# A change to a kernel

A Trainium2 kernel in raw Bass. Each change is traced through the code before it is run; then its result is given, and at the end why.

## The inputs

From the reference program:

~~~python
D_MODEL = 1024
BATCH = 1
SEQ = 512
DEPTH = 2
POOL_GROUPS = 4
POOL_WINDOWS = (2, 4, 8, 16)
POOL_WIDTH = 3 * D_MODEL // 8
POOL_GROUP_DIM = POOL_WIDTH // POOL_GROUPS
CONV_WIDTH = 3 * D_MODEL // 8
HEAD_DIM = 64
DIL_CONFIGS = ((128, 1), (512, 4), (2048, 16))
HEADS_PER_GROUP = 4
ATTN_HEADS = HEADS_PER_GROUP * len(DIL_CONFIGS)
ATTN_WIDTH = ATTN_HEADS * HEAD_DIM
ATTN_OUT_WIDTH = HEADS_PER_GROUP * HEAD_DIM
ROT_DIM = HEAD_DIM // 4
ROPE_THETA = 500000.0
QUERY_BLOCK = 128
N_BRANCHES = 3
IN_SPLITS = (POOL_WIDTH, CONV_WIDTH, CONV_WIDTH, CONV_WIDTH, ATTN_WIDTH, ATTN_WIDTH, ATTN_WIDTH, N_BRANCHES * D_MODEL)
IN_WIDTH = POOL_WIDTH + 3 * CONV_WIDTH + 3 * ATTN_WIDTH + N_BRANCHES * D_MODEL
MEM_LEN = 256
MEM_HEADS = 4
MEM_HEAD_DIM = D_MODEL // 8
MEM_WIDTH = MEM_HEADS * MEM_HEAD_DIM
D_FF = ((8 * D_MODEL // 3 + 127) // 128) * 128
CONV_K = 3
RMS_EPS = 1e-6
GRID_W = 64
CTX_LEN = 256
ROPE_THETA_2 = 10000.0
ROPE_FREQS = HEAD_DIM // 4
A_HEADS = 8
def setup_inputs(seed=0):
    out = dict(first_inputs(seed))
    for name, value in second_inputs(seed + 1).items():
        if name != "x":
            out[name + "_2"] = value
    return out
def setup_inputs(seed=0):
    import zlib
    import numpy as np
    out = dict(_drawn_inputs(seed))
    spreads = {}
    factors = {'b_mod_2': 2.853,
     'norm_g_2': 4.641,
     'qk_norm_a_2': 8.0,
     'diff_lambda_2': 5.485,
     'diff_subln_2': 8.0,
     'sink_c_2': 8.0,
     'rpb_d_2': 8.0}
    for name, (base, spread) in spreads.items():
        noise = np.random.default_rng([zlib.crc32(name.encode()), seed]).standard_normal(out[name].shape)
        drawn = base * np.exp(spread * noise) if base else spread * noise
        out[name] = __import__('jax').numpy.asarray(drawn.astype(out[name].dtype))
    for name, factor in factors.items():
        out[name] = (out[name] * factor).astype(out[name].dtype)
    return out
~~~

## The kernel

This version passes the check below. Parts that the changes do not touch are left out, as marked.

~~~python
from contextlib import ExitStack, contextmanager
import concourse.bass as bass
from concourse import mybir
ALU = mybir.AluOpType
ACT = mybir.ActivationFunctionType
AX = mybir.AxisListType
F32 = mybir.dt.float32
F32R = mybir.dt.float32r
I32 = mybir.dt.int32
P = 128
DEPTH = 2
D = 1024
KB = D // P
T = 512
TC = 256
# ... lines 16 to 18 left out
POOL = 3
HEADS = 4
QKV = 6
MIX_IN = 4 * POOL + 3 * QKV
FF = 2816 // P
DOWN_UNITS = -(-FF // KB)
C_BX, C_BB, C_BC, C_Q, C_K, C_V = POOL, 2 * POOL, 3 * POOL, 4 * POOL, 4 * POOL + QKV, 4 * POOL + 2 * QKV
G_MIX, G_MIXP, G_MEM, G_MEMP, G_KV, G_FFN, G_FFNP = (KB * i for i in range(7))
C_SCALE = 7 * KB
C_CONVB = C_SCALE + POOL
C_CONVF = C_CONVB + 3 * POOL
NPAR = C_CONVF + 3 * FF
SPLIT_AHEAD = 2
# ... lines 32 to 39 left out
MOD_CHUNK = 6
MOD_LAYER = MOD_CHUNK * KB
# ... lines 42 to 48 left out
DR = 14
BW = DR * HD
# ... lines 51 to 56 stand in the diff
    def __init__(self, *names):
        self.n = {name: 0 for name in names}
        self.var = {name: 0 for name in names}
    def at(self, name, more=0):
        return self.n[name] + more + self.var[name]
    def add(self, name, k=1):
        self.n[name] += k
    @contextmanager
    def loop(self, eng, count, **per):
        n0, v0 = dict(self.n), dict(self.var)
        with eng.Fori(0, count) as i:
            for name, k in per.items():
                self.var[name] = i * k + self.var[name]
            yield i
        for name in self.n:
            moved = self.n[name] - n0[name]
            assert moved == per.get(name, 0), (name, moved, per)
            self.n[name] = n0[name] + count * moved
            self.var[name] = v0[name]
def build(nc, stream, modw, crow, x, mem, params1, positions, consts, poolw, masks, ctx, params2, small2, rope2, band, rpb, out):
    with ExitStack() as stack:
        def sem(name):
            return stack.enter_context(nc.semaphore(name))
        top = [0]
        def place(name, shape, dt=F32, at=None):
            size = 1
            for s in shape[1:]:
                size *= s
            if at is None:
                at = top[0]
                top[0] += -(-size // 8) * 8
            return nc.alloc_sbuf_tensor_at(name, shape, dt, offset=base0 + 4 * at)
        base0 = -(-nc.sbuf_base // 32) * 32
        RAW = place("RAW", [P, RAW_SLOTS, D])
# ... lines 91 to 93 left out
        ONES = place("ONES", [P, P])
        COL = place("COL", [P, 16])
        at_par = top[0]
        PAR = place("PAR", [P, DEPTH, NPAR])
        PL = place("PL", [P, NPAR])
# ... lines 99 to 106 left out
        X = place("X", [P, KB, T])
        S0 = top[0]
        SCR_N = 4608
# ... lines 110 to 112 left out
        RS = place("RS", [P, TA], at=S0 + 3 * TA)
        TMP = place("TMP", [P, 2, TA], at=S0 + 4 * TA)
        Z = top[0]
        HHI = place("HHI", [P, KB, T], F32R, at=Z)
        HLO = place("HLO", [P, KB, T], F32R, at=Z + KB * T)
        HVAL = place("HVAL", [P, KB, T], at=Z + KB * T)
        Y = place("Y", [P, KB, T], at=Z)
        ZU = Z + 2 * KB * T
        U = place("U", [P, MIX_IN, T], at=ZU)
        ZB = ZU + MIX_IN * T
        BHI = place("BHI", [P, KB, T], F32R, at=ZB)
        BLO = place("BLO", [P, KB, T], F32R, at=ZB + KB * T)
        ZT = ZB + 2 * KB * T
# ... lines 126 to 129 left out
        CROW = [place(f"CROW{v}", [P, D], at=at) for v, at in enumerate((ZT - D, ZT + 3 * T + 8 + 2 * P))]
        MODW = [place(f"MODW{s}", [P, D], at=S0 + SCR_N - (2 - s) * D) for s in range(2)]
        top1 = ZT + 3 * T + 8 + 2 * P + D
        PU = place("PU", [P, 5, T + 16], at=S0)
        CB = place("CB", [P, 2, T + 2], at=S0 + 5 * (T + 16))
# ... lines 135 to 151 left out
        KV = place("KV", [P, KB, TC], at=ZB)
        VM = place("VM", [P, 2, HEADS * P], at=ZB + KB * TC)
        QM = place("QM", [P, HEADS, T], at=ZB + KB * TC + 2 * HEADS * P)
# ... lines 155 to 157 left out
        FHI = place("FHI", [P, FF, T], F32R, at=ZU)
        FLO = place("FLO", [P, FF, T], F32R, at=ZU + FF * T)
# ... lines 160 to 166 stand in the diff
        at2 = [Z]
        def place2(name, shape, dt=F32):
# ... lines 169 to 213 left out
        FLAT = PS[:].rearrange("p b n -> p (b n)")
# ... lines 215 to 320 left out
        def skewed(half):
            row = HD * (2 * HD - 1)
            return bass.AP(tensor=bias_rows.tensor, offset=(1 - half) * row + HD - 1,
# ... lines 324 to 335 stand in the diff
        val_ready, hi_ready, lo_ready = sem("val_ready"), sem("hi_ready"), sem("lo_ready")
        pooled, pool_mixed = sem("pooled"), sem("pool_mixed")
        vt_done, vt_ready, roped = sem("vt_done"), sem("vt_ready"), sem("roped")
# ... lines 339 to 342 left out
        conv_ready, silu_ready = sem("conv_ready"), sem("silu_ready")
        rows_in, in2, ctx_in = sem("rows_in"), sem("in2"), sem("ctx_in")
        modw_in = [sem(f"modw_in{s}") for s in range(2)]
        crow_in, crow_ready, mod_used = sem("crow_in"), sem("crow_ready"), sem("mod_used")
# ... lines 347 to 349 left out
        sq_summed = sem("sq_summed")
# ... lines 351 to 365 left out
        kept_high, kept_low, first_low = sem("kept_high"), sem("kept_low"), sem("first_low")
# ... lines 367 to 373 stand in the diff
        @block.sync
# ... lines 375 to 385 stand in the diff
            sp.dma_start(MASK0[:], masks[:, 0:T + 3]).then_inc(consts_in, 16)
            sp.dma_start(MASK12[:], masks[:, T + 3:T + 3 + 2 * P]).then_inc(consts_in, 16)
            sp.dma_start(MEM[:], mem).then_inc(mem_in, 16)
            def stream_in(first, last):
                with sp.Fori(first, last) as i:
                    for s in range(RAW_SLOTS):
                        sp.wait_ge(split_ready, i * RAW_SLOTS + (s + 1 - RAW_SLOTS))
# ... lines 393 to 404 left out
        def _(pool):
            for l in range(DEPTH):
                before_up = (l + 1) * UNITS_1 - DOWN_UNITS * KB - 2 * FF
                if l:
                    pool.wait_ge(mod_used, l * MOD_LAYER)
                pool.wait_ge(units_done, before_up - 2 * HEADS - KB)
# ... lines 411 to 420 stand in the diff
            def grid_bias(j):
                pool.wait_ge(grid_in, 64 * (j + 1))
                for h in range(2):
                    b = GRID_BIAS[j % 2][h].rearrange("p (d c) -> p d c", c=HD)
                    nc.gpsimd.tensor_tensor(b, b, CMASK[:].unsqueeze(1).to_broadcast([P, DR, HD]), ALU.add).then_inc(grid_ready, 1)
# ... lines 426 to 484 left out
        def _(pe):
            m = Marks(*MARKS)
            def products(out, slot, b, hi, lo, start, stop):
                nc.tensor.matmul(out, WH[:, slot, b * P:(b + 1) * P], hi, start=start, stop=False)
                nc.tensor.matmul(out, WH[:, slot, b * P:(b + 1) * P], lo, start=False, stop=False)
                return nc.tensor.matmul(out, WL[:, slot, b * P:(b + 1) * P], hi, start=False, stop=stop)
            def unit_in():
                pe.wait_ge(split_ready, m.at("units", 1))
                return m.n["units"] % SLOTS
# ... lines 494 to 521 stand in the diff
                        last = products(bank(3 * slots[0]), slots[0], k, hi[:, k, :], lo[:, k, :], k == 0, k == KB - 1)
                        if k == KB - 1:
                            unit_out(last)
                    if k >= LAG:
                        last = products(bank(3 * slots[1]), slots[1], k - LAG, hi[:, k - LAG, :], lo[:, k - LAG, :], k == LAG, k == KB + LAG - 1)
                unit_out(last)
            def keep_clock(count):
                for _ in range(count):
                    nc.tensor.matmul(bank(5, P), ONES[:], IDENT[:], start=True, stop=True)
# ... lines 531 to 538 left out
            def sum_squares(n, clock=18):
                keep_clock(clock)
                for k in range(KB):
                    m.add("sq")
                    pe.wait_ge(sq_ready, m.at("sq"))
                    for c0 in range(0, n, T):
                        c1 = min(c0 + T, n)
                        last = nc.tensor.matmul(FLAT[:, 6 * T + c0:6 * T + c1], ONES[:], SQ[:, k % 2, c0:c1], start=k == 0, stop=k == KB - 1,
                                                skip_group_check=True)
                    last.then_inc(sq_summed, 1)
# ... lines 549 to 573 left out
            def memory_sums():
                for k in range(KB):
                    m.add("sq")
# ... lines 577 to 589 stand in the diff
                    m.add("pool", 16)
# ... lines 591 to 678 left out
                for q in range(3 * KB):
# ... lines 680 to 711 left out
                    first = q // 3 % 3
# ... lines 713 to 737 left out
                m.add("mem", KB)
# ... lines 739 to 748 stand in the diff
                        last = nc.tensor.transpose(PS[:, 4 + c, hh * P:(hh + 1) * P], KV[:, HEADS + hh, c * P:(c + 1) * P], IDENT[:])
                    last.then_inc(vt_done, 1)
                m.add("vtr", 2)
                pe.wait_ge(vt_ready, m.at("vtr"))
# ... lines 753 to 769 left out
                pe.wait_ge(lo_ready, m.at("lo"))
                for _ in range(HEADS):
                    slot = unit_in()
                    set_in(slot)
                    for b in range(KB):
                        last = products(bank(3 * slot + b // 4), slot, b, OMHI[:, b % 4, :], OMLO[:, b % 4, :], b % 4 == 0, b % 4 == 3)
# ... lines 776 to 783 stand in the diff
                m.add("lo", FF)
                pe.wait_ge(lo_ready, m.at("lo"))
                pe.sem_inc(passed, 1)
                with m.loop(pe, KB // 2, units=2 * DOWN_UNITS, use0=1, use1=1):
                    for p in range(2):
                        set_in(p)
                        for k in range(FF):
                            if k % KB == 0:
                                slot = unit_in()
                            last = products(bank(3 * p), slot, k % KB, FHI[:, k, :], FLO[:, k, :], k == 0, k == FF - 1)
# ... lines 794 to 801 stand in the diff
                parts = ((bank(3 * slot), slice(0, T)), (bank(3 * slot + 1, TC), slice(T, TA)))[:2 if full else 1]
                for k in range(KB):
                    if ready:
                        m.add("lo")
                        pe.wait_ge(lo_ready, m.at("lo"))
# ... lines 807 to 813 left out
            def chunk2_pair(hi, lo, fulls):
                slots = [(m.n["units"] + x) % SLOTS for x in range(2)]
# ... lines 816 to 1095 left out
        def _(act):
            m = Marks(*MARKS)
            A = nc.scalar.activation
            def unit_wait():
                m.add("units")
                act.wait_ge(units_done, m.at("units"))
                return (m.n["units"] - 1) % SLOTS
            def split_high():
                s, d = m.n["w"] % RAW_SLOTS, m.n["w"] % SLOTS
                m.add(f"lap{s}")
                m.add("w")
                act.wait_ge(landed[s], m.at(f"lap{s}") * 16)
                if m.n["w"] > SLOTS:
                    act.wait_ge(units_done, m.at("w", -SLOTS))
                A(WH[:, d, :], RAW[:, s, :], ACT.Copy).then_inc(high_split, 1)
            def take(dst, n=T):
                p = unit_wait()
                m.add(f"use{p}")
                A(dst, PS[:, 3 * p:3 * p + 1, 0:n], ACT.Copy).then_inc(taken[p], 1)
                split_high()
# ... lines 1116 to 1119 left out
            def squares(src, n, before=None):
                for k in range(KB):
                    if before is not None:
                        before(k)
                    dst = square_slot(k)
                    src(k, dst, n)
                m.add("sqt", KB - 1)
            def squares_summed(src, n):
                for k in range(KB):
                    if k >= 2:
                        act.wait_ge(sq_summed, m.at("sum", k - 1))
                    src(k, SQ[:, k % 2, :], n)
                m.add("sum", KB)
# ... lines 1133 to 1136 left out
            def root(n, dst=None, src=None, summed=False):
                if summed:
                    act.wait_ge(sq_summed, m.at("sum"))
                else:
                    m.add("stat")
                    act.wait_ge(stat_done, m.at("stat"))
                inverse_root(RS[:, 0:n] if dst is None else dst, FLAT[:, 6 * T:6 * T + n] if src is None else src).then_inc(root_ready, 1)
# ... lines 1144 to 1149 left out
            def of_x(k, dst, n):
                m.add("x")
                act.wait_ge(x_ready, m.at("x"))
                A(dst[:, 0:n], X[:, k, :], ACT.Square, scale=D ** -0.5).then_inc(sq_ready, 1)
            def high(dst, src, sem_=None):
# ... lines 1155 to 1162 stand in the diff
                def exps(n):
                    m.add("max")
# ... lines 1165 to 1168 left out
                for n in range(count):
                    if n + 1 < count:
                        exps(n + 1)
# ... lines 1172 to 1181 stand in the diff
                    A(MEM_SQ[:, k, :], MEM[:, k, :], ACT.Square, scale=D ** -0.5).then_inc(sq_ready, 1)
                m.add("sum", KB)
            def memory_root():
                act.wait_ge(sq_summed, m.at("sum"))
# ... lines 1186 to 1204 stand in the diff
                    A(RT[:], SIN[:], ACT.Sin, scale=0.5).then_inc(sin_ready, 1)
                    A(COS[:], SIN[:], ACT.Sin).then_inc(sin_ready, 1)
# ... lines 1207 to 1225 left out
                def gate(dst, bk):
# ... lines 1227 to 1287 left out
                    if i == 2:
                        unit_passed()
# ... lines 1290 to 1301 stand in the diff
                    A(VM[:, c, :], bank(4 + c), ACT.Copy).then_inc(vt_ready, 1)
                attention(16, 2, lambda n: FLAT[:, 2 * (n % 2) * T:2 * (n % 2) * T + TC], P ** -0.5, plain_probs)
                for hh in range(HEADS):
                    m.add("otd")
                    act.wait_ge(ot_done, m.at("otd"))
                    A(OMHI[:, hh, :], bank(hh), ACT.Copy).then_inc(hi_ready, 1)
                def of_mo(k, dst, n):
# ... lines 1309 to 1313 left out
                    sq = A(dst[:, 0:n], bank(3 * p + k % 2), ACT.Square, scale=D ** -0.5)
                    sq.then_inc(taken[p] if k % 2 else sq_ready, 1)
                    if k % 2:
                        split_high()
# ... lines 1318 to 1335 stand in the diff
                        unit_wait()
# ... lines 1337 to 1343 stand in the diff
                        if k < KB - 1 or part < DOWN_UNITS - 1:
                            split_high()
                    m.add(f"use{k % 2}")
                    A(Y[:, k, :], bank(3 * (k % 2)), ACT.Copy)
                    A(dst[:, 0:n], bank(3 * (k % 2)), ACT.Square, scale=D ** -0.5).then_inc(taken[k % 2], 1)
# ... lines 1349 to 1353 left out
                squares(of_down, T)
# ... lines 1355 to 1363 stand in the diff
            def spans(full):
                return ((0, slice(0, T)), (1, slice(T, TA)))[:2 if full else 1]
            def squares_x(full, ctx_first):
                for k in range(KB):
                    if k >= 2:
                        act.wait_ge(sq_summed, m.at("sum", k - 1))
# ... lines 1370 to 1593 left out
        def _(dve):
# ... lines 1595 to 1599 left out
            STT = nc.vector.scalar_tensor_tensor
            def split_low():
                s, d = m.n["w"] % RAW_SLOTS, m.n["w"] % SLOTS
                m.add(f"lap{s}")
                m.add("w")
                dve.wait_ge(high_split, m.at("w"))
                TT(WL[:, d, :], RAW[:, s, :], WH[:, d, :].bitcast(F32), ALU.subtract).then_inc(split_ready, 1)
            def par(c):
                return PL[:, c:c + 1]
# ... lines 1609 to 1621 left out
            def y_arrived(k):
                for j in ((0, 1) if k == 1 else (k,)):
                    m.add(f"use{j % 2}")
                for p in range(2) if k == 1 else (k % 2,):
                    dve.wait_ge(taken[p], m.at(f"use{p}", 1))
            def root_inverse(n):
                m.add("root")
                dve.wait_ge(root_ready, m.at("root"))
                dve.sem_inc(passed, 1)
            def low(dst, src, hi):
# ... lines 1632 to 1645 stand in the diff
                    dve.drain()
                    for b in (k, k + 1):
                        TT(X[:, b, :], X[:, b, :], Y[:, b, :], ALU.add).then_inc(x_ready, 1)
# ... lines 1649 to 1656 stand in the diff
                else:
                    m.add("sq", KB)
# ... lines 1659 to 1681 left out
            nc.vector.memset(MX[:], 0.0).then_inc(taken[0], 1)
            nc.vector.memset(DEN[:], 0.0).then_inc(taken[1], 1)
# ... lines 1684 to 1692 stand in the diff
                nc.vector.tensor_copy(POS, SIN[:].bitcast(I32))
# ... lines 1694 to 1700 left out
                for part in TURN_PARTS:
# ... lines 1702 to 1708 stand in the diff
                dve.drain()
                TS(COS[:], RT[:], -2.0, 1.0, ALU.mult, ALU.add)
                dve.drain()
# ... lines 1712 to 1720 stand in the diff
                def split_behind(c):
                    while m.n["w"] < first + SPLIT_AHEAD + c + 1:
                        split_low()
                dve.drain()
# ... lines 1725 to 1735 stand in the diff
                        TT(PU[:, w + 1, 16:], PU[:, w, 16:], PU[:, w, 16 - s:16 - s + T], ALU.add)
# ... lines 1737 to 1742 left out
                    for r, w in rows:
# ... lines 1744 to 1746 left out
                        dve.drain()
# ... lines 1748 to 1753 stand in the diff
                    TT(CB[:, 0, 2:], U[:, C_BC + c, :], U[:, C_BX + c, :], ALU.mult)
# ... lines 1755 to 1835 left out
                for i in range(KB):
# ... lines 1837 to 1845 left out
                    TT(MT[:, i % 2, :], MT[:, i % 2, :], PART[:, i, :], ALU.add).then_inc(merge_done, 1)
                    split_low()
                    m.add("hi")
                    dve.wait_ge(hi_ready, m.at("hi"))
                    STT(MLO[:, i, :], MT[:, i % 2, :], 0.5, MHI[:, i, :].bitcast(F32), ALU.mult, ALU.subtract).then_inc(lo_ready, 1)
                    if i == 2:
# ... lines 1852 to 1864 stand in the diff
                root_inverse(T)
# ... lines 1866 to 1878 stand in the diff
                m.add("units", HEADS)
# ... lines 1880 to 1885 left out
                def mo_arrived(k):
# ... lines 1887 to 1889 left out
                    if k % 2:
                        m.add(f"use{k // 2 % 2}")
                        dve.wait_ge(taken[k // 2 % 2], m.at(f"use{k // 2 % 2}", 1))
                    else:
                        m.add("sq")
                        dve.wait_ge(sq_ready, m.at("sq"))
                for k in range(KB):
                    add_squares(k, T, mo_arrived)
# ... lines 1898 to 1904 stand in the diff
                def modulation(u, v, s):
                    if v == 0:
                        m.add(f"modw{s}")
                        dve.wait_ge(modw_in[s], m.at(f"modw{s}") * 16)
                    dve.sem_inc(passed, 1)
                    TTR(MODW[s][:] if v else FLAT[:, 6 * T:6 * T + D], MODW[s][:], CROW[v][:], 1.0, 0.0, ALU.mult, ALU.add, MODT[:, s, v:v + 1])
# ... lines 1911 to 1938 stand in the diff
                for k in range(KB):
# ... lines 1940 to 1946 left out
                split_low()
# ... lines 1948 to 1954 stand in the diff
            dve.wait_ge(in2, 32)
# ... lines 1956 to 2212 left out
    units = []
# ... lines 2214 to 2246 left out
    stream = np.stack(units).reshape(len(units), P, D)
# ... lines 2248 to 2251 left out
    par = np.stack([np.concatenate([columns(a[n][l]) for n in (
        "norm_mix_pre", "norm_mix_post", "norm_mem_pre", "norm_mem_post", "norm_memkv", "norm_ffn_pre", "norm_ffn_post",
        "pool_scale", "conv_b_w", "conv_ffn_w")], axis=1) for l in range(DEPTH)], axis=1)
# ... lines 2255 to 2313 left out
~~~

## The check

Each version is built for the chip and then run in the instruction-level simulator with its race detector on. The run must end, and the outputs must be finite and agree with the reference within bounds. A version can fail by a data race, a semaphore race, a deadlock, NaN or inf, wrong values, a read of memory that it has not written, or a refusal by the build. The simulator fills memory that was never written with NaN and refuses most reads of bytes that still belong to an earlier tile.

## Change 1, to the kernel above

~~~diff
--- before.py
+++ after.py
@@ -51,6 +51,7 @@
 BIAS_HEADS = 2 * HEADS
 STAGED_AT = 13
 LAG = 4
+RAW_LAG = 2
 RAW_SLOTS = 4
 SLOTS = 2
 class Marks:
@@ -160,7 +161,9 @@
         FT = place("FT", [P, 1, T], at=S0)
         FC = place("FC", [P, 1, T], at=S0 + T)
         UA = place("UA", [P, 1, T + 8], at=S0 + 2 * T)
-        assert 3 * T + 8 <= SCR_N - 2 * D
+        SQ_RAW = place("SQ_RAW", [P, 3, T], at=S0)
+        RF = place("RF", [P, T], at=S0 + 3 * T + 16)
+        assert 4 * T + 16 <= SCR_N - 2 * D
         assert ZU + 2 * FF * T <= ZT - D and ZU + (C_Q + KB) * T + 2 * KB * TC <= ZB
         limit = (nc.sbuf_usable_end - base0) // 4
         assert top1 <= limit, (top1, limit)
@@ -324,12 +327,16 @@
                            ap=[[(DR + 1) * row, BIAS_HEADS], [2 * HD - 2, HD], [row, DR], [1, HD]])
         def bank(b, n=T):
             return PS[:, b, 0:n]
+        def mix_gain(l):
+            return lambda k: PAR[:, l, G_MIX + k:G_MIX + k + 1]
+        UP_TAKEN = (28, 81)
         landed = [sem(f"landed{s}") for s in range(RAW_SLOTS)]
         high_split, split_ready, units_done = sem("high_split"), sem("split_ready"), sem("units_done")
         ones_in, par_in, x_part = sem("ones_in"), sem("par_in"), [sem(f"x_part{j}") for j in range(4)]
         taken = [sem("taken0"), sem("taken1")]
         consts_in, mem_in, pool_in, stored = sem("consts_in"), sem("mem_in"), sem("pool_in"), sem("stored")
         passed = sem("passed")
+        raw_read, up_scaled, gate_scaled = sem("raw_read"), sem("up_scaled"), sem("gate_scaled")
         tables_ready, sin_ready, ang_ready = sem("tables_ready"), sem("sin_ready"), sem("ang_ready")
         x_ready, sq_ready, sq_taken = sem("x_ready"), sem("sq_ready"), sem("sq_taken")
         stat_done, root_ready = sem("stat_done"), sem("root_ready")
@@ -367,7 +374,7 @@
         grid_in, grid_ready = sem("grid_in"), sem("grid_ready")
         RAW_LAPS = tuple(f"lap{s}" for s in range(RAW_SLOTS))
         MARKS = ("sum", "of", "qkh", "qks", "vh", "vs", "r", "sc", "comb", "ptl", "modw0", "modw1", "crow", "modu", "relu", "y", "hsq", "bias", "in2", "units", "use0", "use1", "consts", "mem", "pool", "x", "sq", "sqt", "stat", "root", "val", "hi", "lo", "pooled", "mixed",
-                 "vt", "vtr", "roped", "s", "max", "exp", "pt", "pts", "o", "otk", "merge", "gate", "ab", "conv", "silu", "otd", "inverse", "sums", "w") + RAW_LAPS
+                 "vt", "vtr", "roped", "s", "max", "exp", "pt", "pts", "o", "otk", "merge", "gate", "ab", "conv", "silu", "otd", "inverse", "sums", "rawr", "ups", "gts", "w") + RAW_LAPS
         block = stack.enter_context(nc.Block())
         n_units = DEPTH * UNITS_1 + DEPTH * UNITS_2
         QUAD = {name: 1 for name in RAW_LAPS} | {"w": RAW_SLOTS}
@@ -375,11 +382,15 @@
         def _(sp):
             sp.dma_start(ONES[:], consts[:, P:2 * P]).then_inc(ones_in, 16)
             sp.dma_start(COL[:], consts[:, 2 * P:2 * P + 16]).then_inc(ones_in, 16)
+            sp.dma_start(PAR[:], params1).then_inc(par_in, 16)
+            def first_units(s0, s1):
+                for s in range(s0, s1):
+                    sp.dma_start(RAW[:, s, :], stream[s, :, :]).then_inc(landed[s], 16)
             for j in range(4):
                 sp.dma_start(X[:, 2 * j:2 * j + 2, :], x[:, 2 * j:2 * j + 2, :]).then_inc(x_part[j], 16)
-            sp.dma_start(PAR[:], params1).then_inc(par_in, 16)
-            for s in range(RAW_SLOTS):
-                sp.dma_start(RAW[:, s, :], stream[s, :, :]).then_inc(landed[s], 16)
+                if j == 1:
+                    first_units(0, SPLIT_AHEAD)
+            first_units(SPLIT_AHEAD, RAW_SLOTS)
             sp.dma_start(SIN[:].bitcast(I32), positions.partition_broadcast(P)).then_inc(consts_in, 16)
             sp.dma_start(IDENT[:], consts[:, 0:P]).then_inc(consts_in, 16)
             sp.dma_start(INV16[:].rearrange("p a b -> p (a b)"), consts[:, 2 * P + 16:2 * P + 64]).then_inc(consts_in, 16)
@@ -411,10 +422,21 @@
                 for v in range(2):
                     pool.dma_start(CROW[v][:], crow[v * D:(v + 1) * D].partition_broadcast(P)).then_inc(crow_in, 16)
                 pool.wait_ge(units_done, before_up + 1)
-                for u in range(MOD_LAYER):
+                def load_modulation(u):
                     if u >= 2:
                         pool.wait_ge(mod_used, l * MOD_LAYER + u - 1)
                     pool.dma_start(MODW[u % 2][:], modw[l * MOD_LAYER + u, :, :]).then_inc(modw_in[u % 2], 16)
+                load_modulation(0)
+                load_modulation(1)
+                for j in range(FF):
+                    pool.wait_ge(taken[0], UP_TAKEN[l] + j + 1)
+                    nc.gpsimd.tensor_tensor(UA[:, 0, 8:8 + T], UA[:, 0, 8:8 + T], RF[:], ALU.mult).then_inc(up_scaled, 1)
+                    if j:
+                        load_modulation(j + 1)
+                    pool.wait_ge(silu_ready, l * FF + j + 1)
+                    nc.gpsimd.tensor_tensor(FC[:, 0, :], FC[:, 0, :], RF[:], ALU.mult).then_inc(gate_scaled, 1)
+                for u in range(FF + 1, MOD_LAYER):
+                    load_modulation(u)
             def keep_low(dst, src, hi, n):
                 pool.wait_ge(kept_high, n)
                 nc.gpsimd.tensor_tensor(dst, src, hi.bitcast(F32), ALU.subtract).then_inc(kept_low, 1)
@@ -494,28 +516,56 @@
             def unit_out(last):
                 last.then_inc(units_done, 1)
                 m.add("units")
-            def set_in(p):
-                pe.wait_ge(taken[p], m.at(f"use{p}", 1))
+            def set_in(p, behind=0):
+                pe.wait_ge(taken[p], m.at(f"use{p}", 1 - behind))
                 m.add(f"use{p}")
             def sets_idle():
                 for p in range(2):
                     pe.wait_ge(taken[p], m.at(f"use{p}", 1))
-            def chunk(hi, lo, n=T, ready=False):
+            def chunk(hi, lo, n=T, ready=False, behind=0):
                 slot = unit_in()
-                set_in(slot)
+                set_in(slot, behind)
                 for k in range(KB):
                     if ready:
                         m.add("lo")
                         pe.wait_ge(lo_ready, m.at("lo"))
                     last = products(bank(3 * slot, n), slot, k, hi[:, k, 0:n], lo[:, k, 0:n], k == 0, k == KB - 1)
                 unit_out(last)
-            def chunk_pair(hi, lo):
+            def raw_pair(hi, lo, sums, more, release=False, clock=18):
                 slots = [(m.n["units"] + x) % SLOTS for x in range(2)]
-                keep_clock(16)
-                pe.wait_ge(split_ready, m.at("units", 2))
+                keep_clock(clock)
                 for slot in slots:
                     set_in(slot)
+                for k in range(KB + RAW_LAG):
+                    if k < KB:
+                        if sums:
+                            m.add("sq")
+                            pe.wait_ge(sq_ready, m.at("sq"))
+                            nc.tensor.matmul(FLAT[:, 6 * T:7 * T], ONES[:], SQ_RAW[:, k % 3, :], start=k == 0, stop=k == KB - 1,
+                                             skip_group_check=True).then_inc(sq_summed, 1)
+                        if k == 0:
+                            pe.wait_ge(split_ready, m.at("units", 2))
+                        m.add("lo")
+                        pe.wait_ge(lo_ready, m.at("lo"))
+                        last = products(bank(3 * slots[0] + more), slots[0], k, hi[:, k, :], lo[:, k, :], k == 0, k == KB - 1)
+                        if k == KB - 1:
+                            unit_out(last)
+                    if k >= RAW_LAG:
+                        c = k - RAW_LAG
+                        last = products(bank(3 * slots[1] + more), slots[1], c, hi[:, c, :], lo[:, c, :], c == 0, c == KB - 1)
+                        if release and c < KB - 1:
+                            last.then_inc(raw_read, 1)
+                unit_out(last)
+            def chunk_pair(hi, lo, behind=0):
+                slots = [(m.n["units"] + x) % SLOTS for x in range(2)]
+                if not behind:
+                    keep_clock(16)
+                    pe.wait_ge(split_ready, m.at("units", 2))
+                for slot in slots:
+                    set_in(slot, behind)
                 for k in range(KB + LAG):
+                    if behind and k in (0, LAG):
+                        pe.wait_ge(split_ready, m.at("units", 1 + (k == LAG)))
                     if k < KB:
                         m.add("lo")
                         pe.wait_ge(lo_ready, m.at("lo"))
@@ -577,13 +627,14 @@
                     pe.wait_ge(sq_ready, m.at("sq"))
                     nc.tensor.matmul(FLAT[:, 6 * T:6 * T + TC], ONES[:], MEM_SQ[:, k, :], start=k == 0, stop=k == KB - 1).then_inc(sq_summed, 1)
             pe.wait_ge(ones_in, 32)
-            sum_squares(T, 0)
-            pe.wait_ge(consts_in, 16 * 5)
             for l in range(DEPTH):
-                chunk_pair(HHI, HLO)
+                raw_pair(HHI, HLO, True, 1, release=True, clock=18 if l else 0)
+                if l == 0:
+                    pe.wait_ge(consts_in, 16 * 5)
+                chunk_pair(HHI, HLO, behind=1)
                 if l == 0:
                     memory_sums()
-                with m.loop(pe, (C_V - 2) // 2, units=2, use0=1, use1=1):
+                with m.loop(pe, (C_V - 4) // 2, units=2, use0=1, use1=1):
                     chunk(HHI, HLO)
                     chunk(HHI, HLO)
                 def mixed_pools():
@@ -739,10 +790,10 @@
                 pe.wait_ge(mem_ready, m.at("mem"))
                 for _ in range(KB):
                     chunk(NHI, NLO, TC)
+                raw_pair(HHI, HLO, False, 1)
                 statistics(T)
-                chunk_pair(HHI, HLO)
                 for _ in range(HEADS - 2):
-                    chunk(HHI, HLO)
+                    chunk(HHI, HLO, behind=1)
                 sets_idle()
                 for c in range(2):
                     for hh in range(HEADS):
@@ -776,8 +827,7 @@
                     unit_out(last)
                 m.add("sq", KB // 2)
                 statistics(T)
-                sum_squares(T)
-                chunk_pair(HHI, HLO)
+                raw_pair(HHI, HLO, True, 0)
                 with m.loop(pe, FF - 1, units=2, use0=1, use1=1):
                     chunk(HHI, HLO)
                     chunk(HHI, HLO)
@@ -794,8 +844,6 @@
                             if k % KB == KB - 1 or k == FF - 1:
                                 unit_out(last)
                 statistics(T)
-                if l < DEPTH - 1:
-                    sum_squares(T)
             def chunk2(hi, lo, full, ready=False):
                 slot = unit_in()
                 set_in(slot)
@@ -1155,8 +1203,24 @@
                 m.add("val")
                 act.wait_ge(val_ready, m.at("val"))
                 A(dst, src, ACT.Copy).then_inc(hi_ready, 1)
-            def norm_high(n=T):
+            def raw_high(k, gain):
+                A(HHI[:, k, :], X[:, k, :], ACT.Identity, scale=gain(k)).then_inc(hi_ready, 1)
+            def raw_and_squares(gain, arrived):
                 for k in range(KB):
+                    arrived(k)
+                    if k >= 3:
+                        act.wait_ge(sq_summed, m.at("sum", k - 2))
+                    A(SQ_RAW[:, k % 3, :], X[:, k, :], ACT.Square, scale=D ** -0.5).then_inc(sq_ready, 1)
+                    raw_high(k, gain)
+                m.add("sum", KB)
+            def x_arrived(k):
+                m.add("x")
+                act.wait_ge(x_ready, m.at("x"))
+            def unit_spent():
+                unit_wait()
+                split_high()
+            def norm_high(ks=range(KB), n=T):
+                for k in ks:
                     high(HHI[:, k, :], HVAL[:, k, 0:n])
             def attention(count, kblocks, source, scale, p):
                 n_keys = kblocks * P
@@ -1172,10 +1236,12 @@
                     m.add("pt")
                     act.wait_ge(pt_done, m.at("pt"))
                     A(PTS[:, n % 2, 0:n_keys], FLAT[:, 4 * T:4 * T + n_keys], ACT.Copy).then_inc(pts_ready, 1)
-            def of_x0(k, dst, n):
+            def x_landed(k):
+                if k == 4:
+                    for _ in range(SPLIT_AHEAD):
+                        split_high()
                 if k % 2 == 0:
                     act.wait_ge(x_part[k // 2], 16)
-                A(dst[:, 0:n], X[:, k, :], ACT.Square, scale=D ** -0.5).then_inc(sq_ready, 1)
             def memory_squares():
                 act.wait_ge(mem_in, 16)
                 for k in range(KB):
@@ -1186,19 +1252,23 @@
                 inverse_root(MR[:], FLAT[:, 6 * T:6 * T + TC]).then_inc(mr_ready, 1)
             act.preload_act_table(ACT.Ln)
             act.wait_ge(ones_in, 32)
-            squares_summed(of_x0, T)
-            for _ in range(SPLIT_AHEAD):
-                split_high()
-            root(T, summed=True)
+            act.wait_ge(par_in, 16)
+            raw_and_squares(mix_gain(0), x_landed)
             m.add("mem", 16)
             for l in range(DEPTH):
+                root(T, summed=True)
                 act.wait_ge(layer_ready, l + 1)
                 act.dma_start(POOLW[:], poolw[l, :, :, :]).then_inc(pool_in, 16)
-                norm_high()
+                unit_spent()
+                norm_high((0, 1))
+                unit_spent()
+                norm_high(range(2, KB))
+                for c in range(2):
+                    p = (m.n["units"] - 2 + c) % SLOTS
+                    m.add(f"use{p}")
+                    A(U[:, c, :], bank(3 * p + 1), ACT.Copy).then_inc(taken[p], 1)
                 if l == 0:
                     memory_squares()
-                for c in range(2):
-                    take(U[:, c, :].unsqueeze(1))
                 if l == 0:
                     memory_root()
                     act.wait_ge(ang_ready, 1)
@@ -1290,12 +1360,18 @@
                 squares(of_y, T)
                 act.preload_act_table(ACT.Ln)
                 root(T)
-                squares(of_x, T, before=lambda k: take(KV[:, k:k + 1, :], TC))
+                def of_x_raw(k, dst, n):
+                    of_x(k, dst, n)
+                    raw_high(k, lambda k: PL[:, G_MEM + k:G_MEM + k + 1])
+                squares(of_x_raw, T, before=lambda k: take(KV[:, k:k + 1, :], TC))
                 act.preload_act_table(ACT.Ln)
+                unit_spent()
+                unit_spent()
                 root(T)
-                norm_high()
-                for c in range(HEADS):
-                    take(QM[:, c:c + 1, :])
+                unit_spent()
+                unit_spent()
+                m.add("use0", HEADS // 2)
+                m.add("use1", HEADS // 2)
                 for c in range(2):
                     m.add("vt")
                     act.wait_ge(vt_done, m.at("vt"))
@@ -1318,18 +1394,21 @@
                 squares(of_mo, T)
                 act.preload_act_table(ACT.Ln)
                 root(T)
-                squares_summed(of_x, T)
                 act.preload_act_table(ACT.Ln)
-                root(T, summed=True)
-                norm_high()
-                act.preload_act_table(ACT.Silu)
-                m.add("crow", 2)
-                act.wait_ge(crow_in, m.at("crow") * 16)
-                for v in range(2):
-                    A(CROW[v][:], CROW[v][:], ACT.Silu).then_inc(crow_ready, 1)
-                with m.loop(act, FF // 2, units=4, use0=2, use1=2, conv=2, **QUAD) as i:
+                raw_and_squares(lambda k: PL[:, G_FFN + k:G_FFN + k + 1], x_arrived)
+                root(T, dst=RF[:], summed=True)
+                assert m.n["use0"] + 1 == UP_TAKEN[l], m.n["use0"]
+                def condition():
+                    act.preload_act_table(ACT.Silu)
+                    m.add("crow", 2)
+                    act.wait_ge(crow_in, m.at("crow") * 16)
+                    for v in range(2):
+                        A(CROW[v][:], CROW[v][:], ACT.Silu).then_inc(crow_ready, 1)
+                def up_chunks(i, first=False):
                     for b in range(2):
                         take(UA[:, 0:1, 8:8 + T])
+                        if first and b == 0:
+                            condition()
                         m.add("conv")
                         act.wait_ge(conv_ready, m.at("conv"))
                         A(FC[:, 0, :], FC[:, 0, :], ACT.Silu).then_inc(silu_ready, 1)
@@ -1337,7 +1416,10 @@
                         split_high()
                         m.add("use1")
                         act.wait_ge(taken[1], m.at("use1", 1))
-                        A(FHI[:, bass.ds(2 * i + b, 1), :], FT[:, 0:1, :], ACT.Copy).then_inc(hi_ready, 1)
+                        A(FHI[:, b:b + 1, :] if first else FHI[:, bass.ds(2 * i + (b + 2), 1), :], FT[:, 0:1, :], ACT.Copy).then_inc(hi_ready, 1)
+                up_chunks(0, first=True)
+                with m.loop(act, FF // 2 - 1, units=4, use0=2, use1=2, conv=2, **QUAD) as i:
+                    up_chunks(i)
                 def of_down(k, dst, n):
                     for part in range(DOWN_UNITS):
                         unit_wait()
@@ -1355,9 +1437,8 @@
                 act.preload_act_table(ACT.Ln)
                 root(T)
                 if l < DEPTH - 1:
-                    squares_summed(of_x, T)
                     act.preload_act_table(ACT.Ln)
-                    root(T, summed=True)
+                    raw_and_squares(mix_gain(l + 1), x_arrived)
             act.dma_start(SM[:], small2.partition_broadcast(P)).then_inc(in2, 16)
             act.dma_start(HEAD_ONES, params2[:, PAR2_N:PAR2_N + P]).then_inc(in2, 16)
             act.wait_ge(ctx_in, 32)
@@ -1632,14 +1713,25 @@
                 m.add("hi")
                 dve.wait_ge(hi_ready, m.at("hi"))
                 TT(dst, src, hi.bitcast(F32), ALU.subtract).then_inc(lo_ready, 1)
+            def raw_low(k, gain):
+                m.add("hi")
+                dve.wait_ge(hi_ready, m.at("hi"))
+                STT(HLO[:, k, :], X[:, k, :], gain(k), HHI[:, k, :].bitcast(F32), ALU.mult, ALU.subtract).then_inc(lo_ready, 1)
             def norm_apply(gain):
                 dve.drain()
                 for k in range(KB + 1):
+                    if k < KB - 1:
+                        m.add("rawr")
+                        dve.wait_ge(raw_read, m.at("rawr"))
+                    elif k == KB - 1:
+                        dve.wait_ge(units_done, m.at("units", 2))
+                    if k in (1, 3):
+                        split_low()
                     if k < KB:
                         STT(HVAL[:, k, :], X[:, k, :], par(gain + k), RS[:, 0:T], ALU.mult, ALU.mult).then_inc(val_ready, 1)
                     if k:
                         low(HLO[:, k - 1, :], HVAL[:, k - 1, :], HHI[:, k - 1, :])
-            def residual(gain, add, between=None):
+            def residual(gain, add, between=None, raw=None):
                 for k in range(0, KB, 2):
                     for b in (k, k + 1):
                         STT(Y[:, b, :], Y[:, b, :], par(gain + b), RS[:, 0:T], ALU.mult, ALU.mult)
@@ -1649,8 +1741,14 @@
                     if k and add:
                         for b in (k - 2, k - 1):
                             add_squares(b, T, sq_arrived)
+                    if k and raw is not None:
+                        for b in (k - 2, k - 1):
+                            raw_low(b, raw)
                     if between is not None:
                         between()
+                if raw is not None:
+                    for b in (KB - 2, KB - 1):
+                        raw_low(b, raw)
                 if add:
                     for b in (KB - 2, KB - 1):
                         add_squares(b, T, sq_arrived)
@@ -1684,9 +1782,11 @@
             dve.wait_ge(ones_in, 32)
             dve.wait_ge(par_in, 16)
             m.add("sq", 2 * KB)
-            for _ in range(SPLIT_AHEAD):
-                split_low()
-            root_inverse(T)
+            for k in range(KB):
+                if k == 4:
+                    for _ in range(SPLIT_AHEAD):
+                        split_low()
+                raw_low(k, mix_gain(0))
             def rope_tables():
                 dve.wait_ge(consts_in, 16 * 5)
                 POS, ANG, TURN = COS[:], PU[:, 0, 0:T], PU[:, 1, 0:T]
@@ -1702,7 +1802,6 @@
                     STT(ANG, TURN, -part, ANG, ALU.mult, ALU.add)
                     dve.drain()
                 TS(SIN[:], ANG, PI_IN, -PI_IN, ALU.min, ALU.max).then_inc(ang_ready, 1)
-                split_low()
                 dve.wait_ge(sin_ready, 2)
                 TS(SIN[:], COS[:], COL[:, 2:3], None, ALU.mult)
                 TT(RT[:], RT[:], RT[:], ALU.mult)
@@ -1712,9 +1811,10 @@
             for l in range(DEPTH):
                 nc.vector.tensor_copy(PL[:], PAR[:, l, :]).then_inc(layer_ready, 1)
                 dve.drain()
-                norm_apply(G_MIX)
+                root_inverse(T)
                 use = {0: m.n["use0"], 1: m.n["use1"]}
                 first = m.n["w"] - SPLIT_AHEAD
+                norm_apply(G_MIX)
                 def chunk_in(c):
                     m.n[f"use{c % 2}"] = use[c % 2] + c // 2 + 1
                     dve.wait_ge(taken[c % 2], m.at(f"use{c % 2}", 1))
@@ -1725,11 +1825,13 @@
                 if l == 0:
                     rope_tables()
                 nc.vector.memset(PU[:, :, 0:16], 0.0)
-                nc.vector.memset(CB[:, :, 0:2], 0.0)
                 for c in range(POOL):
                     chunk_in(c)
                     split_behind(2 * c)
-                    nc.vector.tensor_copy(PU[:, 0, 16:], U[:, c, :])
+                    if c < 2:
+                        TT(PU[:, 0, 16:], U[:, c, :], RS[:, 0:T], ALU.mult)
+                    else:
+                        nc.vector.tensor_copy(PU[:, 0, 16:], U[:, c, :])
                     dve.drain()
                     for w in range(c + 2):
                         s = 1 << w
@@ -1748,6 +1850,7 @@
                         TT(U[r, c, 0:16], PU[r, w, 16:32], PU[r, 0, 16:32], ALU.subtract)
                         dve.drain()
                     dve.drain().then_inc(pooled, 1)
+                nc.vector.memset(CB[:, :, 0:2], 0.0)
                 for c in range(POOL):
                     split_behind(C_BC + c)
                     chunk_in(C_BC + c)
@@ -1852,13 +1955,9 @@
                         split_low()
                         m.add("units")
                     dve.drain()
-                def post(gain, next_gain, last=False):
+                def post(gain, raw):
                     root_inverse(T)
-                    residual(gain, False)
-                    if not last:
-                        root_inverse(T)
-                    if next_gain is not None:
-                        norm_apply(next_gain)
+                    residual(gain, False, raw=raw)
                 for k in range(KB):
                     add_squares(k, T, y_arrived)
                     split_low()
@@ -1866,13 +1965,21 @@
                 def split_two():
                     for _ in range(2):
                         split_low()
-                residual(G_MIXP, True, between=split_two)
+                residual(G_MIXP, True, between=split_two, raw=lambda k: par(G_MEM + k))
                 m.add("use0", 4)
                 m.add("use1", 4)
                 m.add("units", KB + KB)
+                def head_in(c):
+                    dve.wait_ge(units_done, m.at("units", c + 1))
+                    p = (m.n["units"] + c) % SLOTS
+                    TT(QM[:, c, :], bank(3 * p + (c < 2)), RS[:, 0:T], ALU.mult).then_inc(taken[p], 1)
+                split_low()
+                split_low()
                 root_inverse(T)
-                norm_apply(G_MEM)
-                for _ in range(HEADS):
+                head_in(0)
+                head_in(1)
+                for c in range(2, HEADS):
+                    head_in(c)
                     split_low()
                 m.add("use0", 2)
                 m.add("use1", 2)
@@ -1898,7 +2005,8 @@
                     if k % 2:
                         split_low()
                 m.add("units", HEADS)
-                post(G_MEMP, G_FFN)
+                post(G_MEMP, lambda k: par(G_FFN + k))
+                root_inverse(T)
                 dve.drain()
                 nc.vector.memset(UA[:, 0, 0:8], 0.0)
                 m.add("crow", 2)
@@ -1911,28 +2019,34 @@
                     if v == 1:
                         dve.drain().then_inc(mod_used, 1)
                         nc.vector.tensor_copy(MODL[:, u, :], MODT[:, s:s + 1, :])
-                dve.wait_ge(crow_ready, m.at("crow"))
-                with m.loop(dve, FF // 2, use0=2, use1=2, units=4, silu=2, hi=2, modw0=1, modw1=1, **QUAD) as i:
+                def up_chunks(i, first=False):
                     for b in range(2):
-                        j = 2 * i + b
+                        j = b if first else 2 * i + (b + 2)
+                        at = (lambda n: slice(n, n + 1)) if first else (lambda n: bass.ds(n, 1))
                         m.add("use0")
-                        dve.wait_ge(taken[0], m.at("use0", 1))
-                        TS(FC[:, 0, :], UA[:, 0, 8:8 + T], PL[:, bass.ds(j + C_CONVF + 2 * FF, 1)], None, ALU.mult)
+                        split_low()
+                        m.add("ups")
+                        dve.wait_ge(up_scaled, m.at("ups"))
+                        TS(FC[:, 0, :], UA[:, 0, 8:8 + T], PL[:, at(j + C_CONVF + 2 * FF)], None, ALU.mult)
                         dve.drain()
-                        STT(FC[:, 0, :], UA[:, 0, 7:7 + T], PL[:, bass.ds(j + C_CONVF + FF, 1)], FC[:, 0, :], ALU.mult, ALU.add)
+                        STT(FC[:, 0, :], UA[:, 0, 7:7 + T], PL[:, at(j + C_CONVF + FF)], FC[:, 0, :], ALU.mult, ALU.add)
                         dve.drain()
-                        STT(FC[:, 0, :], UA[:, 0, 6:6 + T], PL[:, bass.ds(j + C_CONVF, 1)], FC[:, 0, :], ALU.mult, ALU.add).then_inc(conv_ready, 1)
+                        STT(FC[:, 0, :], UA[:, 0, 6:6 + T], PL[:, at(j + C_CONVF)], FC[:, 0, :], ALU.mult, ALU.add).then_inc(conv_ready, 1)
+                        if first and b == 0:
+                            dve.wait_ge(crow_ready, m.at("crow"))
+                        modulation(at(j), 0, b)
                         split_low()
-                        modulation(bass.ds(j, 1), 0, b)
-                        m.add("silu")
-                        dve.wait_ge(silu_ready, m.at("silu"))
+                        m.add("gts")
+                        dve.wait_ge(gate_scaled, m.at("gts"))
                         m.add("units", 2)
                         dve.wait_ge(units_done, m.at("units"))
                         TT(FT[:, 0, :], FC[:, 0, :], bank(3), ALU.mult).then_inc(taken[1], 1)
                         m.add("use1")
-                        split_low()
-                        low(FLO[:, bass.ds(j, 1), :], FT[:, 0:1, :], FHI[:, bass.ds(j, 1), :])
-                        modulation(bass.ds(j, 1), 1, b)
+                        modulation(at(j), 1, b)
+                        low(FLO[:, at(j), :], FT[:, 0:1, :], FHI[:, at(j), :])
+                up_chunks(0, first=True)
+                with m.loop(dve, FF // 2 - 1, use0=2, use1=2, units=4, ups=2, gts=2, hi=2, modw0=1, modw1=1, **QUAD) as i:
+                    up_chunks(i)
                 m.add("units", DOWN_UNITS * KB)
                 dve.drain()
                 u = FF
@@ -1948,7 +2062,7 @@
                 assert u == MOD_LAYER, u
                 dve.drain()
                 nc.vector.tensor_copy(MOD[:, l * MOD_LAYER:(l + 1) * MOD_LAYER, :], MODL[:])
-                post(G_FFNP, None, l == DEPTH - 1)
+                post(G_FFNP, mix_gain(l + 1) if l < DEPTH - 1 else None)
             dve.drain()
             dve.wait_ge(ctx_in, 32)
             TT(MOD[:], MOD[:], BMOD.unsqueeze(2).to_broadcast([P, MOD_UNITS, 2]), ALU.add)
~~~

### Trace

1. The hunks, in order.
   - RAW_LAG is new. SQ_RAW (S0..S0+1536 words) and RF (S0+1552..2064) are placed.
   - mix_gain, UP_TAKEN, three semaphores (raw_read, up_scaled, gate_scaled) and their marks are new.
   - SP loads PAR first and moves the first two RAW slots between X parts.
   - Pool scales UA and FC by RF, between MODW loads.
   - PE: `set_in(behind)`, `raw_pair`, and a `chunk_pair` that can run behind. The layer starts, the memory Q heads and the first FFN pair use them.
   - ACT: raw_high, raw_and_squares, unit_spent, and a peeled first FFN pair.
   - DVE: raw_low, norm_apply waiting on raw_read, RS scaling of pool chunks 0 and 1, `head_in`, and a peeled FFN pair.

2. Does the start of layer 0 deadlock? ACT at k=3 waits sq_summed>=1. PE gives that before `if k == 0: pe.wait_ge(split_ready, ...)`. At k=4 `x_landed` issues both split_high calls before the wait for sum 2. DVE reaches its two split_low calls after raw_low(3), which needs hi_ready 4; ACT gave that at k=3. PE then has split_ready 2 and lo_ready, and goes on to sum k=1. At k=7 ACT waits sum 5, which needs lo_ready 4. The chain moves.

3. Is SQ_RAW overwritten too soon? Slot k%3 at k=3 is slot 0, and the wait is `m.at("sum", k - 2)` = 1, so sum 0 has been read. At k=7 (slot 1) sum 5 covers k=4. No overlap in time.

4. PSUM sets. In layer 0 `raw_pair(..., 1)` waits taken>=1 (the MX and DEN memsets) and writes banks 1 and 4. `chunk_pair(behind=1)` waits 1 again and writes banks 0 and 3, so the raw banks stay intact. The next `chunk` waits taken>=3: memset, raw copy, chunk copy. ACT copies with `p = (m.n["units"] - 2 + c) % SLOTS` = 0, 1 and reads banks 1 and 4. The loop has (24-4)/2 = 10 trips, so 2+2+20 = 24 chunks, as before. The sums use bank 6.

5. Does norm_apply overwrite raw operands? HVAL and HLO share bytes. DVE waits raw_read k+1 for k=0..6 and units_done+2 for k=7. raw_read is attached to the second unit's last product of block c, issued after the first unit's block c, and the Trainium skill's TensorE page says MATMULs complete in program order. ACT writes HHI[k] only after val_ready, so that is covered too. There are seven increments and seven marks per layer.

6. The split calls in norm_apply. At k=1 DVE needs high_split 3, which the first unit_spent gives. ACT then does norm_high 0 and 1. DVE reaches k=3 after low(1), and ACT gives high_split 4 in its second unit_spent, when units_done>=2. PE's behind pair waits split 3, then split 4 at k=LAG. There is no cycle. `first` is taken before these splits, so split_behind counts them.

7. RS now lives into the pool stage. If TA is 768 (T+TC), RS[0:T] is S0+2304..2816. PU rows 0..3 end at 2112, and the pads of row 4 end at 2128. Chunk 0 writes rows up to 2 and chunk 1 rows up to 3. Row 4 overlaps RS only in chunk 2, which does not read RS. CB starts at 2640, inside RS, but its memset now comes after the pool loop.

8. Memory heads. PE runs raw_pair in banks 1 and 4, then two chunks with behind=1 in 0 and 3. `bank(3 * p + (c < 2))` matches. The raw_pair needs HHI, which shares bytes with Y: ACT's raw_high(k) follows x_ready, attached to the add that last reads Y[k]. DVE's raw_low(k-2) waits on ACT's earlier block, while KV takes continue with split_two. sets_idle waits for four taken increments before QM is read. ACT adds use0 and use1 by 2 each, and DVE does likewise. The two split_low calls before root_inverse are met by two unit_spent calls before `root(T)`; PE runs statistics after the raw pair. No engine waits backwards.

9. FFN algebra. The hidden state is raw x·gain; up is multiplied by RF before the convolution, and FC after Silu is multiplied by RF, so bank(3) times FC gives the normalised product. The convolution shifts tokens after scaling, so it is correct.

10. FFN buffers. UA (1024..1544) overlaps SQ_RAW slot 2. DVE's memset of UA[0:8] stands after `root_inverse(T)`, and ACT's root waits for every sum, so it is ordered. RF ends at 2064, below MODW (from 2560). MODW 0 overlaps RS, but Pool loads it after units_done before_up+1, which needs lo_ready for all eight blocks, after the last residual read of RS. The body of inverse_root is left out.

11. Pool pacing. UP_TAKEN must be uses plus one memset: 15 mix, 4 output, 4 KV, 2 heads, 2 memory output give 27, so 28. A layer adds 27+22+4 = 53, giving 81. Both match, and an assert repeats it. At j=1 load_modulation(2) waits mod_used 1, which DVE gives in trip 0 after gate_scaled 1, already sent. At j=21 it waits 21, from trip 20. Loads run 0, 1, 2..22, 23..47, each once.

12. UA and FC hand-offs. ACT take → taken[0] → Pool → up_scaled → DVE convolution → conv_ready → ACT Silu → silu_ready → Pool → gate_scaled → DVE multiply. ACT's next take of UA follows conv_ready. RF was written by ACT before the take that Pool waits on. GpSimd touches only SBUF here, as the Trainium skill's PSUM page requires.

13. Loop marks. The peeled trips run j=0, 1; ten loop trips cover 2..21. Each body has four splits on ACT and DVE, ups=2, gts=2, hi=2, units=4. First-trip slices are `slice(n, n+1)`, so shapes hold. Could the DVE multiply overtake the second split? ACT makes that split after unit_wait for the gate, which does not depend on the multiply. Closed.

14. Layer handover. PAR supplies the l+1 gain, so PL is not needed early. Six roots on ACT meet six root_inverse calls per layer. RS is rewritten after all x_ready.

15. The SQ and MEM_SQ placements are left out. No printed line shows a fault. The riskiest new access is RS kept through the pool rows, closed by the moved CB memset and the `c < 2` test. A pass is expected.

Verdict before the run: it passes the check (chance of passing: 77 in 100).

### Result

The version passed the check. It also gave the right result on a Trainium2 chip.

## Why change 1 passed

A near version deadlocked:

~~~text
DeadlockException: Deadlock detected!
simulate(): machine quiescent with 17 timeline(s) still parked — deadlock:
  core 0 I-1265: parked on SemWait { wait: SyncWait { sync_type: semaphore, id: 105, ant_name: Some("split_ready"), wait_mode: sem_ge_imm, wait_value: Some(2), wait_reg: None }, receive_overhead_ns: 12 }
  core 0 I-13341: parked on SemWait { wait: SyncWait { sync_type: semaphore, id: 171, ant_name: Some("sq_summed"), wait_mode: sem_ge_imm, wait_value: Some(1), wait_reg: None }, receive_overhead_ns: 8 }
[cut]
~~~

From that version to this one:

~~~diff
--- before.py
+++ after.py
@@ -532,8 +532,7 @@
                     last = products(bank(3 * slot, n), slot, k, hi[:, k, 0:n], lo[:, k, 0:n], k == 0, k == KB - 1)
                 unit_out(last)
-            def raw_pair(hi, lo, sums, more, release=False):
+            def raw_pair(hi, lo, sums, more, release=False, clock=18):
                 slots = [(m.n["units"] + x) % SLOTS for x in range(2)]
-                keep_clock(18)
-                pe.wait_ge(split_ready, m.at("units", 2))
+                keep_clock(clock)
                 for slot in slots:
                     set_in(slot)
@@ -545,4 +544,6 @@
                             nc.tensor.matmul(FLAT[:, 6 * T:7 * T], ONES[:], SQ_RAW[:, k % 3, :], start=k == 0, stop=k == KB - 1,
                                              skip_group_check=True).then_inc(sq_summed, 1)
+                        if k == 0:
+                            pe.wait_ge(split_ready, m.at("units", 2))
                         m.add("lo")
                         pe.wait_ge(lo_ready, m.at("lo"))
@@ -627,7 +628,8 @@
                     nc.tensor.matmul(FLAT[:, 6 * T:6 * T + TC], ONES[:], MEM_SQ[:, k, :], start=k == 0, stop=k == KB - 1).then_inc(sq_summed, 1)
             pe.wait_ge(ones_in, 32)
-            pe.wait_ge(consts_in, 16 * 5)
             for l in range(DEPTH):
-                raw_pair(HHI, HLO, True, 1, release=True)
+                raw_pair(HHI, HLO, True, 1, release=True, clock=18 if l else 0)
+                if l == 0:
+                    pe.wait_ge(consts_in, 16 * 5)
                 chunk_pair(HHI, HLO, behind=1)
                 if l == 0:
@@ -1801,5 +1803,4 @@
                     dve.drain()
                 TS(SIN[:], ANG, PI_IN, -PI_IN, ALU.min, ALU.max).then_inc(ang_ready, 1)
-                split_low()
                 dve.wait_ge(sin_ready, 2)
                 TS(SIN[:], COS[:], COL[:, 2:3], None, ALU.mult)
~~~

It holds because of where `raw_pair` waits for its weights. In layer 0, `raw_and_squares` on ACT waits `m.at("sum", k - 2)`, so sq_summed>=1, at k=3. Only at k=4 does `x_landed` call `split_high` twice, and DVE calls `split_low` twice only after `raw_low(3)`, which needs ACT's k=3. PE therefore must issue the k=0 sum before asking for split_ready 2. The printed line does so: `if k == 0:` `pe.wait_ge(split_ready, m.at("units", 2))` stands after the sum matmul.

The near version had that wait above the loop. PE held for two splits, ACT held at k=3 for a sum PE had not issued, and the splits lay behind ACT's wait: a cycle. The message shows both ends: I-1265 parked on split_ready 2, I-13341 on sq_summed 1. It names no engine; from the code they are likely PE and ACT. The other parked timelines are cut.

The rule is from the code: a wait must not stand before work that its own producer needs.

With `consts_in` now awaited after the first `raw_pair`, `clock=0` in layer 0 keeps `keep_clock` from reading IDENT before it has arrived. The message does not show the effect of the other two hunks: not run separately.

The trace in hindsight. Step 2 decided it: it put the sum before the split_ready wait and followed k=3, k=4 and k=7 with values 1, 2 and 5, all of which recount correctly. No step that bears on the result is false; step 1's "SP loads PAR first" is loose, since the printed lines load ONES and COL ahead of PAR. Step 15 ranked the RS region above this wait as the riskiest place; the near run points to the wait. The trace never looked at `keep_clock` and IDENT, which `clock=0` guards. Step 7 rested on TA = 768, and step 11's breakdown into 27 on uses in left-out lines, though the printed assert settles its sum. The pass settles the hand-offs of steps 8 and 10 to 14 for this run, and the separate chip result settles the output there.

To carry over. When one engine's loop both waits for another's partial sums and issues the weight splits the other needs, run the first trips by hand and check that no wait for splits that lie behind the loop's first wait for a sum stands ahead of the first sum.
